# A change to a kernel

A Trainium2 kernel in raw Bass. Each change is traced through the code before it is run; then its result is given, and at the end why.

## The inputs

From the reference program:

~~~python
D_MODEL = 1024
BATCH = 1
SEQ = 256
DEPTH = 2
CHUNK = 64
N_MIXERS = 2
N_ATTN_LAYERS = (DEPTH + 1) // 2
N_REC_LAYERS = DEPTH // 2
N_HEADS = 16
HEAD_DIM = D_MODEL // N_HEADS
LEFT_CHUNKS = 8
BAND_CHUNKS = LEFT_CHUNKS + 1
BAND = BAND_CHUNKS * CHUNK
MAX_REL_DIST = 128
N_REL = 2 * MAX_REL_DIST + 1
NEG_INF = -1e30
D_RNN = D_MODEL
N_RG_BLOCKS = 8
RG_BLOCK = D_RNN // N_RG_BLOCKS
CONV_WIDTH = 4
RG_C = 8.0
D_FF = 4 * D_MODEL
RMS_EPS = 1e-6
N_A = DEPTH // 2
N_B = DEPTH - N_A
PLE_DIM = 256
RWKV_HEAD = 64
RWKV_HEADS = D_MODEL // RWKV_HEAD
DECAY_LORA = 64
ICLR_LORA = 64
GN_EPS = 64e-5
DIFF_HEAD = 64
DIFF_HEADS = D_MODEL // (2 * DIFF_HEAD)
ROPE_DIMS = DIFF_HEAD // 4
ROPE_THETA = 500000.0
Q_BLOCK = 128
NORM_EPS = 1e-6
SUBLN_EPS = 1e-5
_drawn_inputs = setup_inputs
def setup_inputs(seed=0):
    out = dict(first_inputs(seed))
    for name, value in second_inputs(seed + 1).items():
        if name != "x":
            out[name + "_2"] = value
    return out
def setup_inputs(seed=0):
    import zlib
    import numpy as np
    out = dict(_drawn_inputs(seed))
    spreads = {}
    factors = {'rec_b_ga': 8.0,
     'rec_b_gx': 8.0,
     'norm_post_2': 3.445,
     'a_lnx_g_2': 4.387,
     'a_lnx_b_2': 3.594,
     'kv_norm_2': 4.99,
     'b_subln_2': 6.981,
     'ple_norm_2': 3.707}
    for name, (base, spread) in spreads.items():
        noise = np.random.default_rng([zlib.crc32(name.encode()), seed]).standard_normal(out[name].shape)
        drawn = base * np.exp(spread * noise) if base else spread * noise
        out[name] = jnp.asarray(drawn.astype(out[name].dtype))
    for name, factor in factors.items():
        out[name] = (out[name] * factor).astype(out[name].dtype)
    return out
~~~

## The kernel

This version passes the check below. Parts that the changes do not touch are left out, as marked.

~~~python
from contextlib import ExitStack
import numpy as np
import concourse.bass as bass
from concourse import mybir
ALU = mybir.AluOpType
ACT = mybir.ActivationFunctionType
F32 = mybir.dt.float32
F32R = mybir.dt.float32r
AX = mybir.AxisListType
P = 128
SEQ, D = 256, 1024
NT, KT = SEQ // P, D // P
HALF = 512
HEADS, HD = 16, 64
EPS = 1e-6
PIECE = 1024
RING = 8
W_QKV, W_O, W_MLP0, W_REC, W_RO, W_MLP1 = 0, 6, 8, 24, 29, 31
W_RKVG, W_OUT_A, W_PLE0, W_KVQG, W_OUT_B, W_PLE1, W_TILES = 47, 55, 57, 60, 68, 70, 73
REC = ["x0", "x1", "x2", "x3", "x4", "x5", "g0", "x6", "x7", "g1", "y0", "y1", "g2", "g3", "y2", "y3", "y4", "y5", "y6", "y7"]
# ... lines 21 to 28 stand in the diff
    SPLITS.append(SPLITS[-1] + (_m not in PLAIN_PIECES))
COLS = ["norm_mix0", "norm_mix1", "norm_mlp0", "norm_mlp1", "b_in_x", "b_in_y", "conv_w0", "conv_w1", "conv_w2",
        "conv_w3", "conv_b", "b_ga", "b_gx", "a_param", "norm_pre0", "norm_pre1", "kv_norm",
        "mu0", "mu1", "mu2", "mu3", "mu4", "mu5"]
# ... lines 33 to 36 left out
for _name, _n in (("ident", 128), ("tri_incl", 128), ("mask_x", 256), ("mask_a", 192), ("causal", 384),
# ... lines 38 to 67 left out
def build(nc, x, w, cols, rows, consts, relt, lora1, lora2, pT, lam, out):
    with ExitStack() as ctx:
        def sb(name, shape):
            return ctx.enter_context(nc.sbuf_tensor(name, shape, F32))
        def sem(name):
            return ctx.enter_context(nc.semaphore(name))
# ... lines 74 to 84 left out
        psum = ctx.enter_context(nc.psum_tensor("psum", [P, 8, HALF], F32))
        def C(name):
            a, n = CONSTS[name]
            return con[:, a:a + n]
# ... lines 89 to 117 left out
        S = 2048
        high_r = place_r("high_r", 12 * S, RING * PIECE)
        piece_landed = [sem(f"piece_landed{i}") for i in range(RING)]
        high_made, low_made, piece_used = sem("high_made"), sem("low_made"), sem("piece_used")
        x_landed = sem("x_landed")
        par_landed, con_landed = sem("par_landed"), sem("con_landed")
        row_landed = [sem(f"row_landed{i}") for i in range(5)]
        act_step, dve_step, pool_step = sem("act_step"), sem("dve_step"), sem("pool_step")
        stat_sum, stat_var, stat_root, rstd_ready = sem("stat_sum"), sem("stat_var"), sem("stat_root"), sem("rstd_ready")
        h_ready = sem("h_ready")
        xg_high, xg_low = sem("xg_high"), sem("xg_low")
        first_low = sem("first_low")
        tp_filled = sem("tp_filled")
        tp_act, tp_dve = sem("tp_act"), sem("tp_dve")
        out_stored = sem("out_stored")
        N_STATS = 12
        STAT = {i: n + 1 for n, i in enumerate((0, 1, 3, 6, 8, 9))}
        ss, var, root, rstd = little(2 * N_STATS), little(2 * N_STATS), little(2 * N_STATS), little(2 * N_STATS)
# ... lines 136 to 152 left out
        def hold_clock(bank, n, square=None):
            sq = ident if square is None else square
            for _ in range(n):
                nc.tensor.matmul(psum[:, bank, 0:P], sq, sq, start=True, stop=True)
        def pe_transposes(pe, inst, src, ready=None, blocks=range(4)):
# ... lines 158 to 168 left out
        def pe_transposes_of_tile(pe, inst, src, t, ready=None):
# ... lines 170 to 189 left out
        def evacuate_pair(eng, inst, i, dst, b):
# ... lines 191 to 193 left out
            if i % 2 == 0:
                nc.scalar.copy(dd, filling(g)).then_inc(tp_act, 1)
# ... lines 196 to 199 left out
        def evacuate(eng, inst, b, dst, gain=None):
# ... lines 201 to 249 left out
        qkv_act, qkv_dve = sem("qkv_act"), sem("qkv_dve")
        sc_done, sc_read, mx_ready, exp_done, pt_filled, pt_copied, pv_done, o_ready = (
            sem(n) for n in ("sc_done", "sc_read", "mx_ready", "exp_done", "pt_filled", "pt_copied", "pv_done", "o_ready"))
        bias_ready = [sem(f"bias_ready{i}") for i in range(2)]
        z_relu, zz_ready, z_high, z_low = sem("z_relu"), sem("zz_ready"), sem("z_high"), sem("z_low")
        mask_set = sem("mask_set")
        ones_set = sem("ones_set")
        x_read, y_read, xc_ready, gates_read, og_high, og_low = (
            sem(n) for n in ("x_read", "y_read", "xc_ready", "gates_read", "og_high", "og_low"))
        scan_done, cb_ready = sem("scan_done"), sem("cb_ready")
        xn_ready, pad_zero, decay_ready, decay_part, m2_ready, m_ready, g_ready = (
            sem(n) for n in ("xn_ready", "pad_zero", "decay_ready", "decay_part", "m2_ready", "m_ready", "g_ready"))
        lor_landed, lam_landed = sem("lor_landed"), sem("lam_landed")
        mix_ready, lora_filled, lora_out, lora2_filled, lora2_read, sig_ready, cum_filled, cum_prev, decays, last_filled, last_read = (
            sem(n) for n in ("mix_ready", "lora_filled", "lora_out", "lora2_filled", "lora2_read", "sig_ready",
                             "cum_filled", "cum_prev", "decays", "last_filled", "last_read"))
        proj_act, proj_dve, kk_raw, kk_sq, kk_var, kk_root, kk_unit, k_ready, beta_kap, khat, bonus = (
            sem(n) for n in ("proj_act", "proj_dve", "kk_raw", "kk_sq", "kk_var", "kk_root", "kk_unit", "k_ready",
                             "beta_kap", "khat", "bonus"))
        hg_ready, h_tile0 = sem("hg_ready"), sem("h_tile0")
        part_sq, part_gain, h_half, gate_gain = sem("part_sq"), sem("part_gain"), sem("h_half"), sem("gate_gain")
        core_filled, core_dve, core_act, core_pool = ([sem(f"{n}{b}") for b in range(2)] for n in
                                                      ("core_filled", "core_dve", "core_act", "core_pool"))
        state_filled, state_ready, ys_filled, y_sq, y_var, y_root, y_ready, bv_ready, y_cent = (
            sem(n) for n in ("state_filled", "state_ready", "ys_filled", "y_sq", "y_var", "y_root", "y_ready",
                             "bv_ready", "y_cent"))
        r_ready = sem("r_ready")
        ys_taken = sem("ys_taken")
        gate_act, ge_ready = sem("gate_act"), sem("ge_ready")
        kv_act, kv_dve, roped, lam_sum, lam_exp, comb_ready, o_act, o_sq, o_var, o_root, od_ready, o_taken, rd_ready, b_scaled = (
            sem(n) for n in ("kv_act", "kv_dve", "roped", "lam_sum", "lam_exp", "comb_ready", "o_act", "o_sq", "o_var",
                             "o_root", "od_ready", "o_taken", "rd_ready", "b_scaled"))
        lam_done, w2_part = sem("lam_done"), sem("w2_part")
        a_ready = sem("a_ready")
        gate_pass, h_token, xb_high_made, xb_low_made = (sem(n) for n in ("gate_pass", "h_token", "xb_high_made", "xb_low_made"))
        tail_sq, tail_var, tail_root = sem("tail_sq"), sem("tail_var"), sem("tail_root")
        qn, kn, vn = (view(i * S, NT, D) for i in (0, 1, 2))
        qT, kT = view(3 * S, KT, SEQ), view(4 * S, KT, SEQ)
        ones = view(0, P)
        on = view(5 * S, NT, D)
        bias = view(6 * S, HEADS, 384)
# ... lines 291 to 293 left out
        XH, XL, XBH, XBL = (shaped(place_r(name, at * S, S), (KT, SEQ)) for name, at in
                            (("x_high", 10), ("x_low", 11), ("xb_high", 6), ("xb_low", 7)))
        xT2, xTb2 = (XH, XL), (XBH, XBL)
        table_spot = little(1)
        def junk_at(i):
            return view((5 if i < 6 else 8) * S, NT, D)
        nmx = little(2 * 2 * HEADS).rearrange("p (h t) -> p h t", t=2)
        sums = little(2 * 2 * HEADS).rearrange("p (h t) -> p h t", t=2)
        rsum = little(2 * 2 * HEADS).rearrange("p (h t) -> p h t", t=2)
# ... lines 303 to 310 stand in the diff
        zh, zl = (shaped(place_r(name, at * S, S), (2, 4, SEQ)) for name, at in (("zz_high", 1), ("zz_low", 2)))
        def used_piece(eng, m):
            eng.wait_ge(piece_used, m + 1)
        def used(eng, n):
            used_piece(eng, 4 * n + 3)
        def piece_ready(pe, m):
            if m in PLAIN_PIECES:
# ... lines 318 to 326 left out
        def pe_piece(pe, n, i, bank, lhs):
            m = 4 * n + i
            for t in range(NT):
# ... lines 330 to 336 stand in the diff
                    for q, (a, b) in enumerate(pairs):
                        ins = nc.tensor.matmul(psum[:, bank + t, :], a, b, start=(k == 0 and q == 0),
                                               stop=(k == KT - 1 and q == len(pairs) - 1))
            ins.then_inc(piece_used, 1)
        def pe_piece_of_tile(pe, n, i, bank, lhs, t):
            m = 4 * n + i
            tt = slice(t * P, (t + 1) * P)
            for j in range(2):
                k = 2 * i + j
                pairs = parts([x_[:, k, tt] for x_ in lhs], (high(m, 2, HALF)[:, j, :], low(m, 2, HALF)[:, j, :]))
                for q, (a, b) in enumerate(pairs):
                    ins = nc.tensor.matmul(psum[:, bank + t, :], a, b, start=(k == 0 and q == 0), stop=(k == KT - 1 and q == 2))
            return ins
        def pe_chunk(pe, n, c, lhs, banks_free, ready=None):
            for i in range(4):
# ... lines 352 to 356 left out
                pe_piece(pe, n, i, 2 * (c % 2), lhs)
# ... lines 358 to 384 left out
        xn5 = view(4 * S, NT, D)
# ... lines 386 to 388 left out
        WORK = 23040
        MN = view(10 * S, KT, 5, 64)
        M_OF, N_OF = {1: 3, 2: 0}, {0: 1, 1: 4, 2: 2}
        GR = 8
        U = [view(WORK + 4096 * b, GR, 5, HD) for b in range(2)]
        OFF = [view(WORK + 4096 * b + 2560, 2, GR, HD) for b in range(2)]
        WU = [view(WORK + 4096 * b + 2560, GR, P) for b in range(2)]
        XX = [view(WORK + 4096 * b + 3584, GR, HD) for b in range(2)]
        HF = KT // 2
        Sg = [[None] + [view(at + 256 * g, HF, 64) for g in range(3)] for at in (WORK + 8192, WORK)]
        stmp = [view(at + 768, HF, 64) for at in (WORK + 8192, WORK)]
        STATE_BANK, YS_BANKS = [3, 4], [(3, 7), (5, 6)]
        xg = view(9 * S, KT, SEQ)
# ... lines 402 to 406 left out
        ge = view(5 * S, NT, D)
        pss = [little(4).rearrange("p (c t) -> p c t", c=2) for _ in range(4)]
        posted = view(6 * S, NT, D)
# ... lines 410 to 412 left out
        mixture = {"k": xm[0], "w": view(4 * S, KT, SEQ), "a": view(5 * S, KT, SEQ), "v": xm[0], "r": xm[1], "g": xg}
        hg = view(7 * S, NT, D)
# ... lines 415 to 417 left out
        def part_added(m, t, c):
            return (h_ready, 2 * m + 2) if (t, c) == (1, 1) else (h_tile0, 3 * m + 2 * t + c + 1)
        DVE_AT = {s_: i for i, s_ in enumerate(["x0", "x1", 1, 2, 3, 4, 5, 6, 7, 8, 9, 10, 11])}
# ... lines 421 to 426 stand in the diff
        ORDER.append((11, 1))
        def slot(fi, hh, t):
            return 4 * hh + 2 * fi + t
        def core_wait(eng, sems, table, pp, b, step):
            eng.wait_ge(sems[b], pp * len(table) + table[step] + 1)
        kD, vD, qD, gD = (view(i * S, NT, D) for i in (0, 1, 2, 3))
        kDT, qDT, oD, oD2 = view(4 * S, KT, SEQ), view(5 * S, KT, SEQ), view(6 * S, NT, D), view(7 * S, NT, D)
# ... lines 434 to 436 left out
        lamb = view(9 * S + 1536, 4, 64)
        lamp = view(9 * S + 1792, 2, 64)
        lams, lame, nlam = little(2), little(2), little(1)
# ... lines 440 to 447 stand in the diff
        LAM0 = 0.8 - 0.6 * float(np.exp(-0.3))
        rd = [little(4).rearrange("p (c t) -> p c t", c=2) for _ in range(2)]
        def mlp_order():
# ... lines 451 to 459 left out
        def project_act(act, c):
            dst, half = QKV[c]
            used(act, W_QKV + c)
            nc.scalar.activation(dst[:, 0, half * HALF:(half + 1) * HALF], psum[:, QKV_BANK[c], :], ACT.Copy,
                                 scale=rstd[:, 0:1]).then_inc(qkv_act, 1)
        def project_dve(dve, c):
            dst, half = QKV[c]
            used(dve, W_QKV + c)
            nc.vector.tensor_scalar(dst[:, 1, half * HALF:(half + 1) * HALF], psum[:, QKV_BANK[c] + 1, :],
                                    rstd[:, 1:2], None, ALU.mult).then_inc(qkv_dve, 1)
        def attention_act(act, split_until):
            for hh in range(HEADS + 1):
# ... lines 472 to 484 left out
                if hh >= 1:
# ... lines 486 to 489 left out
                    nc.scalar.copy(sbuf_pt[:, g % 2, :], psum[:, 6 + g % 2, 0:384]).then_inc(pt_copied, 1)
# ... lines 491 to 504 left out
        def head_outputs(dve, settle, g):
# ... lines 506 to 508 left out
            dst = on[:, :, 4 * g * HD:(4 * g + 4) * HD].rearrange("p t (h d) -> p h t d", d=HD)
            src = psum[:, O_BANK[g], :].rearrange("p (h t d) -> p h t d", t=NT, d=HD)
# ... lines 511 to 599 left out
        def _(pool):
# ... lines 601 to 615 left out
            def load_row(r):
                pool.dma_start(row[:, r % 5, :], bass.AP(rows.tensor, r * D, [[0, P], [1, D]])).then_inc(row_landed[r % 5], 16)
# ... lines 618 to 653 left out
            nc.gpsimd.tensor_tensor(bonus_v.rearrange("p t (h d) -> p t h d", d=HD), vN.rearrange("p t (h d) -> p t h d", d=HD),
                                    bon.unsqueeze(3).broadcast_to([P, NT, HEADS, HD]), ALU.mult).then_inc(bv_ready, 1)
            for pp in range(GROUPS):
                for b in range(2):
# ... lines 658 to 663 stand in the diff
                    pool.wait_ge(row_landed[lb % 5], 16 * (lb // 5 + 1))
                    nc.gpsimd.tensor_tensor(bonus_v, bonus_v, row[:, lb % 5, :].unsqueeze(1).broadcast_to([P, NT, D]),
                                            ALU.add).then_inc(bv_ready, 1)
            for i in range(4):
                u = slice(2 * i, 2 * i + 2)
                pool.wait_ge(xg_high, i + 1)
                nc.gpsimd.tensor_tensor(XBL[:, u, :], xg[:, u, :], read(XBH[:, u, :]), ALU.subtract).then_inc(xg_low, 1)
            low_until(4 * W_PLE0)
            used(pool, W_RKVG + 7)
# ... lines 673 to 677 left out
            cosb = C("cos").rearrange("p (t f) -> p t f", t=NT).unsqueeze(2).broadcast_to([P, NT, 8, 8])
            sinb = C("sin").rearrange("p (t f) -> p t f", t=NT).unsqueeze(2).broadcast_to([P, NT, 8, 8])
# ... lines 680 to 719 left out
        def _(act):
            engines["act"] = act
            steps = [0]
            def settle(ins):
                steps[0] += 1
                ins.then_inc(act_step, 1)
                act.wait_ge(act_step, steps[0])
            def moments(i, src=h, tiles_ready=None):
# ... lines 728 to 733 left out
                nc.scalar.activation(root[:, 2 * i:2 * i + 2], var[:, 2 * i:2 * i + 2], ACT.Sqrt).then_inc(stat_root, 1)
            made = [0]
            LAST = 4 * W_TILES
            def split_until(until):
                for m in range(made[0], min(until, LAST)):
                    if m not in PLAIN_PIECES:
# ... lines 740 to 742 left out
                        nc.scalar.copy(high(m), raw(m)).then_inc(high_made, 1)
# ... lines 744 to 777 left out
            def tail_roots(i, n, t, done):
                act.wait_ge(tail_var, done)
                nc.scalar.activation(of_tile(root, i, n, t), of_tile(var, i, n, t), ACT.Sqrt).then_inc(tail_root, 1)
# ... lines 781 to 841 left out
            def og_high_part(i):
                act.wait_ge(o_ready, 5 + i)
                u = slice(2 * i, 2 * i + 2)
                nc.scalar.copy(XBH[:, u, :], og[:, u, :]).then_inc(og_high, 1)
# ... lines 846 to 872 left out
            def projected(c, dst):
                used(act, W_RKVG + c)
                nc.scalar.copy(dst[:, :, (c % 2) * HALF:(c % 2 + 1) * HALF], pair_out(c)).then_inc(proj_act, 1)
# ... lines 876 to 885 left out
            nc.scalar.copy(lt[0:64, 1, :], psum[0:64, 5, 0:SEQ]).then_inc(lora_out, 1)
# ... lines 887 to 903 left out
            nc.scalar.copy(pc.rearrange("p f g -> p (f g)"), psum[:, 4, 0:32]).then_inc(last_read, 1)
            act.wait_ge(bonus, 2)
            projected(4, vN)
            for n, (inst, slots) in enumerate(TF):
# ... lines 908 to 915 left out
            def y_deviation(half):
                act.wait_ge(y_var, half + 1)
                u = slice(8 * half, 8 * half + 8)
# ... lines 919 to 924 stand in the diff
                        y_square(0)
                        y_deviation(0)
                    f0, B = 4 * pp + 2 * b, 4 * b
                    core_wait(act, core_filled, PE_AT, pp, b, s_)
                    eight = lambda k: psum[:, B + k, :].rearrange("p (q n) -> p q n", q=GR)
                    if s_ == 2:
                        act.wait_ge(core_pool[b], pp + 1)
                        nc.scalar.copy(U[b][:, :, 1, :], eight(1))
                        ins = nc.scalar.copy(U[b][:, :, 3, :], eight(3))
                    elif s_ == 3:
                        nc.scalar.copy(U[b][:, :, 1, :], eight(1))
                        ins = nc.scalar.copy(XX[b], eight(2))
                    elif s_ == 4:
                        ins = nc.scalar.copy(XX[b], eight(2))
                    elif s_ in (6, 8):
                        ins = nc.scalar.copy(XX[b], eight(1))
                    elif s_ == 10:
                        ins = nc.scalar.activation(WU[b][:, 0:4, :], psum[:, B + 1, :].rearrange("p (q n) -> p q n", q=4),
# ... lines 943 to 949 left out
                    if pp == 1 and b == 1 and s_ in (2, 4, 6, 8):
                        u = slice(2 * (s_ // 2 - 1), 2 * (s_ // 2))
                        nc.scalar.copy(XBH[:, u, :], xg[:, u, :]).then_inc(xg_high, 1)
            core_wait(act, core_filled, PE_AT, GROUPS - 1, 0, 11)
            core_wait(act, core_filled, PE_AT, GROUPS - 1, 1, 11)
# ... lines 955 to 967 left out
            def post_root(i):
                act.wait_ge(stat_var, STAT[i])
                nc.scalar.activation(root[:, 2 * i:2 * i + 2], var[:, 2 * i:2 * i + 2], ACT.Sqrt).then_inc(stat_root, 1)
# ... lines 971 to 981 left out
            def embed(i, tile, e_n, T):
# ... lines 983 to 992 left out
                for t in range(NT):
# ... lines 994 to 997 left out
                    nc.scalar.activation(ge[:, t, HALF:D], psum[:, 6 + t, :], ACT.Sigmoid).then_inc(gate_act, 1)
# ... lines 999 to 1022 left out
            def kvqg_act(c):
                dst, j = KVQG[c]
# ... lines 1025 to 1038 left out
            def heads_square(g):
                act.wait_ge(pv_done, HEADS + 4 * g + 4)
                dst = oD2[:, :, g * HALF:(g + 1) * HALF].rearrange("p t (h d) -> p h t d", d=P)
                src = psum[:, 2:4, :].rearrange("p b (h t d) -> p (b h) t d", h=2, t=NT)
                nc.scalar.activation(dst, src, ACT.Square).then_inc(o_sq, 1)
# ... lines 1044 to 1047 left out
            for hh in range(HEADS + 2):
# ... lines 1049 to 1068 left out
                if hh < HEADS:
                    act.wait_ge(mx_ready, HEADS + hh + 1)
# ... lines 1071 to 1080 left out
                if hh >= 3 and hh % 2 == 1:
                    g = (hh - 3) // 2
                    act.wait_ge(pt_filled, HEADS + g + 1)
                    if g >= 2:
                        act.wait_ge(pv_done, HEADS + g - 1)
                    nc.scalar.copy(pt2[:, g % 2, :], psum[:, 6 + g % 2, 0:384]).then_inc(pt_copied, 1)
# ... lines 1087 to 1094 left out
        def _(dve):
            engines["dve"] = dve
            steps = [0]
            def settle(ins):
                steps[0] += 1
                ins.then_inc(dve_step, 1)
                dve.wait_ge(dve_step, steps[0])
            def rms(i, n=D, eps=EPS):
# ... lines 1103 to 1106 left out
                nc.vector.reciprocal(rstd[:, 2 * i:2 * i + 2], root[:, 2 * i:2 * i + 2]).then_inc(rstd_ready, 1)
# ... lines 1108 to 1180 left out
            for t in range(NT):
# ... lines 1182 to 1186 left out
                nc.vector.tensor_scalar(var[:, k], ss[:, k], 1.0 / D, EPS, ALU.mult, ALU.add).then_inc(tail_var, 1)
# ... lines 1188 to 1190 left out
                nc.vector.tensor_scalar(xn[:, t, :], h[:, t, :], rstd[:, k], None, ALU.mult).then_inc(xn_ready, 1)
# ... lines 1192 to 1257 left out
            r4 = rstd[:, 8:10]
            for t in range(NT):
                for c in range(2):
                    hl = slice(c * HALF, (c + 1) * HALF)
                    add_part(t, c)
                    dve.wait_ge(*part_added(1, t, c))
                    nc.vector.tensor_tensor(hg[:, t, hl], h[:, t, hl], nf[:, hl], ALU.mult).then_inc(hg_ready, 1)
                dve.wait_ge(tail_sq, 4 + 4 * t + 4)
# ... lines 1266 to 1280 stand in the diff
                if name == "v":
                    used(dve, W_RKVG + 1)
                if name == "g":
# ... lines 1284 to 1306 left out
            for i, (dst, name) in enumerate(((sg, "w0"), (aN, "a0"))):
                r_ = row_of(name)
                dve.wait_ge(lora2_filled, i + 1)
                nc.vector.tensor_tensor(dst, four_banks, r_.unsqueeze(1).broadcast_to([P, NT, D]), ALU.add).then_inc(lora2_read, 1)
# ... lines 1311 to 1357 left out
            def first_state(half):
                for b in range(2):
                    core_wait(dve, core_act, ACT_AT, half, b, 11)
                    core_wait(dve, core_dve, DVE_AT, half, b, 11)
# ... lines 1362 to 1364 left out
            def next_state(half, g):
                dve.wait_ge(state_filled, 2 * half + g)
                src = psum[:, STATE_BANK[half], 256 * (g - 1):256 * g].rearrange("p (f n) -> p f n", f=HF)
                settle(nc.vector.tensor_tensor(stmp[half], src, MN[:, half * HF:(half + 1) * HF, N_OF[g], :], ALU.add))
                nc.vector.tensor_tensor(Sg[half][g + 1], stmp[half], pcg(half, g), ALU.mult).then_inc(state_ready, 1)
            def take_outputs(half, par):
                dve.wait_ge(ys_filled, half + 1)
                for t, r_ in ((0, slice(64, P)), (1, slice(0, P))):
                    part = yN[r_, t, half * HALF:(half + 1) * HALF].rearrange("p (f c d) -> p f c d", c=2, d=HD)[:, :, par]
                    src = psum[r_, YS_BANKS[half][par], 256 * t:256 * t + 256].rearrange("p (f d) -> p f d", f=HF)
# ... lines 1375 to 1398 left out
            for pp in range(GROUPS):
                for s_, b in ORDER:
                    f0, B = 4 * pp + 2 * b, 4 * b
                    if pp == 1 and b == 1 and s_ == 1:
                        first_state(0)
                    if pp == 1 and b == 0:
# ... lines 1405 to 1411 left out
                    core_wait(dve, core_filled, PE_AT, pp, b, s_)
                    eight = lambda k: psum[:, B + k, :].rearrange("p (q n) -> p q n", q=GR)
                    Z = U[b][:, :, 0, :]
                    if isinstance(s_, str):
                        fi = int(s_[1])
                        mk = C("mask_x").unsqueeze(1).broadcast_to([P, NT, 4 * HD])
                        for hh in range(2):
                            q = slot(fi, hh, 0)
                            ins = nc.vector.tensor_tensor(U[b][:, q:q + 2, 1:5, :].rearrange("p t a n -> p t (a n)"),
# ... lines 1421 to 1430 stand in the diff
                        dve.wait_ge(core_pool[b], pp + 1)
                        ins = nc.vector.tensor_tensor(Z, eight(0), Z, ALU.add)
                    elif s_ == 4:
                        ins = nc.vector.tensor_tensor(Z, eight(3), Z, ALU.add)
# ... lines 1435 to 1440 left out
                    elif s_ == 10:
                        ins = nc.vector.tensor_scalar(WU[b][:, 4:8, :], psum[:, B + 2, :].rearrange("p (q n) -> p q n", q=4),
                                                      -1.0, None, ALU.mult)
                    else:
                        nc.vector.tensor_copy(MN[:, f0:f0 + 2, 3:5, :].rearrange("p f g i -> p f (g i)"),
                                              psum[:, B + 3, 0:256].rearrange("p (f n) -> p f n", f=2))
                        for c, src in enumerate((psum[:, B + 1, 0:256], psum[:, B + 3, 256:512])):
# ... lines 1448 to 1451 left out
                    ins.then_inc(core_dve[b], 1)
# ... lines 1453 to 1472 left out
            def add_normed(i, e):
# ... lines 1474 to 1476 left out
                nc.vector.tensor_scalar(var[:, rows2], ss[:, rows2], 1.0 / D, EPS, ALU.mult, ALU.add).then_inc(stat_var, 1)
                dve.wait_ge(stat_root, STAT[i])
                nc.vector.reciprocal(rstd[:, rows2], root[:, rows2]).then_inc(rstd_ready, 1)
# ... lines 1480 to 1498 left out
            def embed_dve(i, e_n, T, name):
# ... lines 1500 to 1507 left out
                for t in range(NT):
                    k = slice(2 * i + t, 2 * i + t + 1)
                    dve.wait_ge(gate_act, 3 * e_n + 2 + t)
                    nc.vector.tensor_tensor(ge[:, t, HALF:D], psum[:, 2 + t, :], ge[:, t, HALF:D], ALU.mult).then_inc(ge_ready, 1)
# ... lines 1512 to 1515 left out
                    nc.vector.tensor_scalar(var[:, k], ss[:, k], 1.0 / D, EPS, ALU.mult, ALU.add).then_inc(tail_var, 1)
# ... lines 1517 to 1542 left out
            def kvqg_dve(c):
                dst, j = KVQG[c]
# ... lines 1545 to 1557 left out
            def heads_norm(g):
# ... lines 1559 to 1561 left out
                dst = oD[:, :, hl].rearrange("p t (h d) -> p h t d", d=P)
                src = psum[:, 2:4, :].rearrange("p b (h t d) -> p (b h) t d", h=2, t=NT)
                per_head = rs_y[:, :, u].rearrange("p t h -> p h t").unsqueeze(3).broadcast_to([P, 4, NT, P])
                nc.vector.tensor_tensor(dst, src, per_head, ALU.mult).then_inc(o_taken, 1)
# ... lines 1566 to 1571 left out
            for hh in range(HEADS + 1):
                if hh < HEADS:
                    dve.wait_ge(sc_done, HEADS + hh + 1)
                    if hh >= 4:
                        dve.wait_ge(pt_filled, HEADS + hh // 2 - 1)
                    buf = sd[:, hh % 4, :]
                    nc.vector.scalar_tensor_tensor(out=buf, in0=psum[:, 4 + hh % 2, 0:384], scalar=HD ** -0.5,
                                                   in1=C("causal"), op0=ALU.mult, op1=ALU.add).then_inc(sc_read, 1)
                    dve.wait_ge(sc_read, HEADS + hh + 1)
                    nc.vector.tensor_reduce(nmx[:, hh, 1:2], buf[:, 0:256], AX.X, ALU.max, negate=True)
                    nc.vector.tensor_reduce(nmx[:, hh, 0:1], buf[:, 256:384], AX.X, ALU.max, negate=True).then_inc(mx_ready, 1)
                if hh >= 2 and hh % 2 == 0:
                    g = hh // 2 - 1
                    dve.wait_ge(exp_done, HEADS + 2 * g + 2)
                    if g >= 2:
                        dve.wait_ge(comb_ready, g - 1)
                    nc.vector.reciprocal(rd[g % 2], sums[:, 2 * g:2 * g + 2, :]).then_inc(rd_ready, 1)
# ... lines 1589 to 1608 left out
        def _(pe):
# ... lines 1610 to 1614 left out
            hold_clock(0, 14)
# ... lines 1616 to 1618 left out
            def qkv_piece(c, i):
                piece_ready(pe, 4 * (W_QKV + c) + i)
                pe_piece(pe, W_QKV + c, i, QKV_BANK[c], xT2)
            for c in range(2):
                for i in range(4):
                    if c == 0:
                        transposed(pe, T_H0)(i)
                    qkv_piece(c, i)
            qkv_out(1)
            for i in range(4):
                qkv_piece(2, i)
                if i == 0:
                    for b in range(2):
                        pe_transpose_pair(pe, T_Q, b, qn, b)
                if i == 1:
# ... lines 1634 to 1640 stand in the diff
                    if hh >= 2:
                        pe.wait_ge(sc_read, hh - 1)
                    p0, f = HD * (hh % 2), hh // 2
# ... lines 1644 to 1650 left out
                if hh < 8:
                    for n in range(FILLED[hh], FILLED[hh + 1]):
                        if n % 4 == 0:
                            qkv_out((2, 3, 5)[n // 4])
                        qkv_piece(3 + n // 4, n % 4)
# ... lines 1656 to 1682 left out
            for t in range(NT):
                if t == 1:
                    hold_clock(0, 6)
                pe.wait_ge(xn_ready, t + 1)
# ... lines 1687 to 1718 left out
            pe_chunk(pe, W_RO + 1, 1, xTb2, lambda pe, c: pe.wait_ge(y_read, 4), lambda i: pe.wait_ge(og_low, i + 1))
            pe_transposes(pe, T_H3, h, h_halves(pe, 3))
            mlp_pe(pe, 1, T_H3)
            for t in range(NT):
                if t == 1:
                    hold_clock(0, 16)
                pe.wait_ge(xn_ready, NT + t + 1)
# ... lines 1726 to 1824 left out
            for pp in range(GROUPS):
                for s_, b in ORDER:
                    f0, B = 4 * pp + 2 * b, 4 * b
                    dve_did = lambda st, p_=pp: core_wait(pe, core_dve, DVE_AT, p_, b, st)
                    act_did = lambda st, p_=pp: core_wait(pe, core_act, ACT_AT, p_, b, st)
# ... lines 1830 to 1846 left out
                    if isinstance(s_, str):
                        fi = int(s_[1])
                        f = f0 + fi
                        if fi == 0 and pp > 0:
                            dve_did(11, pp - 1)
                            act_did(11, pp - 1)
                        for t in range(NT):
                            for k, left in enumerate((bT, khT)):
                                for hh, c in CORNERS:
                                    hr = here[hh]
                                    ins = nc.tensor.matmul(psum[here[c], B + 2 * hh + fi, 256 * t + P * k:256 * t + P * k + P],
                                                           left[hr, f, tok(t, c)], KR[hr, f, :, tok(t, c)], start=True, stop=True)
                    elif s_ == 1:
                        dve_did("x0")
                        for fi in range(2):
                            for t in range(NT):
                                for hh, c in CORNERS:
                                    n = HD * (2 * fi + t)
                                    ins = nc.tensor.matmul(psum[here[c], B + 2 * hh, n:n + HD], KR[here[hh], f0 + fi, 0, tok(t, c)],
# ... lines 1866 to 1871 stand in the diff
                    elif s_ == 3:
                        dve_did(2)
                        act_did(2)
                        pe.wait_ge(core_pool[b], pp + 1)
# ... lines 1876 to 1883 left out
                    elif s_ == 5:
                        dve_did(4)
                        act_did(4)
# ... lines 1887 to 1892 stand in the diff
                        dve_did(s_ - 1)
                        act_did(s_ - 1)
                        ins = both(0, X_, U1)
                    elif s_ == 10:
                        dve_did(9)
                        for fi, hh, t, q in many:
                            for w_, rhs in enumerate((lambda c: kap[here[c], t, head(fi, hh)], lambda c: u[here[c], q, 3, :])):
                                for c in range(2):
                                    n = P * (q % 4) + HD * w_
                                    ins = nc.tensor.matmul(psum[here[c], B + 1 + q // 4, n:n + HD], z_(q, c), rhs(c),
                                                           start=True, stop=True)
                    else:
                        act_did(10)
                        dve_did(10)
                        if pp == 1:
                            pe.wait_ge(ys_taken, 2)
                        for fi in range(2):
                            f = f0 + fi
                            for t in range(NT):
# ... lines 1912 to 1925 left out
                                for hh, c in CORNERS:
                                    q = slot(fi, hh, t)
                                    n = (256 if c else 0) + P * fi + HD * t
                                    nc.tensor.matmul(psum[here[hh], B + 1 + 2 * c, n:n + HD], wu[here[c], q, 0:64], u[here[c], q, 2, :],
                                                     start=True, stop=True)
                                for hh in range(2):
                                    q = slot(fi, hh, t)
                                    for c in range(2):
                                        o = psum[here[c], B, 256 * t + HD * (2 * fi + hh):256 * t + HD * (2 * fi + hh) + HD]
                                        nc.tensor.matmul(o, u[here[c], q, 4, :], vN[here[c], t, head(fi, hh)], start=True, stop=False)
                                        ins = nc.tensor.matmul(o, u[here[c], q, 2, :], wu[here[c], q, 64:128], start=False, stop=True)
                    ins.then_inc(core_filled[b], 1)
                    if pp == 1 and b == 1 and s_ in (4, 5):
                        state_step(0, s_ - 3)
                    if pp == 1 and b == 1 and s_ == 6:
                        state_outputs(0)
            def core_done(b):
                core_wait(pe, core_dve, DVE_AT, GROUPS - 1, b, 11)
                core_wait(pe, core_act, ACT_AT, GROUPS - 1, b, 11)
            def gate_piece(j, i):
# ... lines 1946 to 1954 stand in the diff
            state_step(1, 1)
            gate_piece(0, 1)
            state_step(1, 2)
# ... lines 1958 to 1964 left out
            def embed_pe(tile, e_n, T):
                pe.wait_ge(lor_landed, 48 + 16 * e_n)
                hold_clock(4, 3)
# ... lines 1968 to 2013 left out
            hold_clock(0, 14)
            pe_transposes_of_tile(pe, T_H7, h, 1, token_ready(1))
            def kvqg_out(n):
                pe.wait_ge(kv_act, n)
                pe.wait_ge(kv_dve, min(n, 6))
            def kvqg_piece(c, i):
                piece_ready(pe, 4 * (W_KVQG + c) + i)
                pe_piece(pe, W_KVQG + c, i, KVQG_BANK[c], KVQG_X[c])
            for c in range(2):
                for i in range(4):
# ... lines 2024 to 2027 left out
                    kvqg_piece(c, i)
            kvqg_out(1)
            for i in range(4):
                kvqg_piece(2, i)
                if i == 1:
# ... lines 2033 to 2041 stand in the diff
                    if hh >= 2:
                        pe.wait_ge(sc_read, HEADS + hh - 1)
                    p0, f = HD * (hh % 2), hh // 2
                    q, k = qDT[p0:p0 + HD, f, :], kDT[p0:p0 + HD, f, :]
                    nc.tensor.matmul(psum[:, 4 + hh % 2, 0:256], q[:, P:2 * P], k, start=True, stop=True)
                    nc.tensor.matmul(psum[:, 4 + hh % 2, 256:384], q[:, 0:P], k[:, 0:P], start=True, stop=True).then_inc(sc_done, 1)
                if hh in PAIR_AT2:
                    i, which, b = PAIR_AT2[hh]
                    kvqg_out(4 + which)
                    pe.wait_ge(roped, 3 + which)
                    pe_transpose_pair(pe, T_QB, i, (kD, qD)[which], b)
                if hh < HEADS:
                    for n in range(FILLED2[hh], FILLED2[hh + 1]):
                        if n % 4 == 0:
                            kvqg_out((2, 3, 5, 6, 7)[n // 4])
                        kvqg_piece(3 + n // 4, n % 4)
                if hh == 5:
                    kvqg_out(4)
# ... lines 2060 to 2064 left out
                if hh in PV_AT2:
                    g = PV_AT2[hh]
                    pe.wait_ge(pt_copied, HEADS + g + 1)
# ... lines 2068 to 2073 left out
                if 3 <= hh < HEADS + 3 and hh % 2 == 1:
                    g = (hh - 3) // 2
                    if hh == HEADS + 1:
                        pe.wait_ge(sc_read, 2 * HEADS)
                        pe.wait_ge(od_ready, 1)
                        pe_transposes(pe, T_OB, oD, blocks=(0, 1))
                    if g >= 2:
                        pe.wait_ge(pt_copied, HEADS + g - 1)
# ... lines 2082 to 2130 left out
    both = np.stack([gates, gates], 1).transpose(4, 0, 1, 2, 3, 5).reshape(P, 4096)
# ... lines 2132 to 2186 left out
~~~

## The check

Each version is built for the chip and then run in the instruction-level simulator with its race detector on. The run must end, and the outputs must be finite and agree with the reference within bounds. A version can fail by a data race, a semaphore race, a deadlock, NaN or inf, wrong values, a read of memory that it has not written, or a refusal by the build. The simulator fills memory that was never written with NaN and refuses most reads of bytes that still belong to an earlier tile.

## Change 1, to the kernel above

~~~diff
--- before.py
+++ after.py
@@ -21,8 +21,7 @@
 REC_AT = {name: 4 * W_REC + i for i, name in enumerate(REC)}
 PLAIN = {W_RO, W_PLE0, W_PLE1} | set(range(W_RKVG, W_RKVG + 7))
 UNUSED_PIECES = {4 * n + i for n in (W_PLE0, W_PLE1) for i in (2, 3)}
-GATE_SPLIT = {4 * (W_RKVG + 6) + i for i in (1, 2, 3)}
-PLAIN_PIECES = {REC_AT[f"g{i}"] for i in range(4)} | {4 * n + i for n in PLAIN for i in range(4)} - GATE_SPLIT
+PLAIN_PIECES = {REC_AT[f"g{i}"] for i in range(4)} | {4 * n + i for n in PLAIN for i in range(4)}
 MLP_TILES = set(range(W_MLP0, W_MLP0 + 16)) | set(range(W_MLP1, W_MLP1 + 16))
 SPLITS = [0]
 for _m in range(4 * W_TILES):
@@ -303,8 +302,8 @@
         QKV = [(qn, 0), (kn, 0), (vn, 0), (qn, 1), (kn, 1), (vn, 1)]
         QKV_BANK = [0, 2, 0, 2, 0, 0]
         O_BANK = [2, 3, 0, 1]
-        FILL = [2, 1, 1, 2, 2, 2, 1, 1]
-        FILLED = [sum(FILL[:hh]) for hh in range(len(FILL) + 1)]
+        FILL = [1, 1, 1, 2, 2, 2, 1, 1]
+        FILLED = [1 + sum(FILL[:hh]) for hh in range(len(FILL) + 1)]
         TILE_AT = {2: 3, 4: 4, 7: 5}
         PAIR_AT = {4: (0, 0, 2), 5: (1, 0, 3), 6: (2, 1, 2), 7: (3, 1, 3)}
         zr, zz = view(0, 4, SEQ), view(1024, 4, SEQ)
@@ -330,7 +329,7 @@
                 tt = slice(t * P, (t + 1) * P)
                 for j in range(2):
                     k = 2 * i + j
-                    if m in PLAIN_PIECES:
+                    if n in PLAIN:
                         pairs = ((lhs[:, k, tt], raw(m, 2, HALF)[:, j, :]),)
                     else:
                         pairs = parts([x_[:, k, tt] for x_ in lhs], (high(m, 2, HALF)[:, j, :], low(m, 2, HALF)[:, j, :]))
@@ -421,6 +420,8 @@
         ACT_AT = {s_: i for i, s_ in enumerate([2, 3, 4, 6, 8, 10, 11])}
         PE_AT = {s_: i for i, s_ in enumerate(["x0", "x1"] + list(range(1, 12)))}
         GROUPS = 2
+        off_raw, off_made = ([sem(f"{n}{b}") for b in range(2)] for n in ("off_raw", "off_made"))
+        raw_blocks = lambda B: psum[:, B:B + 4:2, 0:256].rearrange("p h (q n) -> p h q n", q=4)
         ORDER = [("x0", 0), ("x1", 0), (1, 0), ("x0", 1), ("x1", 1)]
         for _s in range(2, 12):
             ORDER += [(_s, 0), (_s - 1, 1)]
@@ -440,8 +441,8 @@
         KVQG = [(kD, 0), (qD, 0), (vD, 0), (kD, 1), (qD, 1), (vD, 1), (gD, 0), (gD, 1)]
         KVQG_BANK = [0, 2, 0, 2, 0, 0, 0, 0]
         KVQG_X = [xTb2, xT2, xTb2, xTb2, xT2, xTb2, xT2, xT2]
-        FILL2 = [2, 1, 1, 2, 2, 2, 1, 1, 1, 1, 1, 1, 1, 1, 1, 1]
-        FILLED2 = [sum(FILL2[:hh]) for hh in range(HEADS + 1)]
+        FILL2 = [0, 1, 1, 2, 2, 2, 1, 1, 1, 1, 1, 1, 1, 1, 1, 1]
+        FILLED2 = [2 + sum(FILL2[:hh]) for hh in range(HEADS + 1)]
         TILE_AT2 = {2: 3, 4: 4, 7: 5, 11: 6, 15: 7}
         PAIR_AT2 = {5: (0, 0, 2), 6: (1, 0, 3), 7: (2, 1, 2), 8: (3, 1, 3)}
         PV_AT2 = {2 * g + 5 + (g >= 4): g for g in range(8)}
@@ -658,6 +659,11 @@
                     core_wait(pool, core_dve, DVE_AT, pp, b, "x1")
                     nc.gpsimd.tensor_tensor(U[b][:, :, 0, :], U[b][:, :, 1, :], C("eye2").unsqueeze(1).broadcast_to([P, GR, HD]),
                                             ALU.add).then_inc(core_pool[b], 1)
+                    pool.wait_ge(off_raw[b], pp + 1)
+                    for m in range(2):
+                        mk = C("mask_a")[:, (m + 1) * HD:(m + 2) * HD].unsqueeze(1).broadcast_to([P, GR, HD])
+                        ins = nc.gpsimd.tensor_tensor(OFF[b][:, m], OFF[b][:, 1], mk, ALU.mult)
+                    ins.then_inc(off_made[b], 1)
                 if pp == 0:
                     lb = ROWS.index("lnx_b")
                     pool.wait_ge(bv_ready, 1)
@@ -919,6 +925,9 @@
                 nc.scalar.activation(rt_y[:, :, u], vr_y[:, :, u], ACT.Sqrt).then_inc(y_root, 1)
             for pp in range(GROUPS):
                 for s_, b in ORDER:
+                    if s_ == 1:
+                        core_wait(act, core_filled, PE_AT, pp, b, 1)
+                        nc.scalar.copy(OFF[b][:, 1].rearrange("p (h q) n -> p h q n", h=2), raw_blocks(4 * b)).then_inc(off_raw[b], 1)
                     if s_ not in ACT_AT:
                         continue
                     if pp == 1 and s_ == 11 and b == 0:
@@ -1266,15 +1275,14 @@
                 tail_sum(1, 4, t)
                 tail_sum(2, 5, t)
                 k4, k5 = slice(8 + t, 9 + t), slice(10 + t, 11 + t)
+                nc.vector.tensor_scalar(var[:, k5], ss[:, k5], 1.0 / D, None, ALU.mult)
                 settle(nc.vector.tensor_scalar(var[:, k4], ss[:, k4], 1.0 / D, EPS, ALU.mult, ALU.add))
-                settle(nc.vector.reciprocal(var[:, k5], var[:, k4]))
-                settle(nc.vector.tensor_tensor(var[:, k5], var[:, k5], ss[:, k5], ALU.mult))
-                nc.vector.tensor_scalar(var[:, k5], var[:, k5], 1.0 / D, EPS, ALU.mult, ALU.add).then_inc(tail_var, 1)
+                nc.vector.scalar_tensor_tensor(out=var[:, k5], in0=var[:, k4], scalar=EPS, in1=var[:, k5], op0=ALU.mult,
+                                               op1=ALU.add).then_inc(tail_var, 1)
                 dve.wait_ge(tail_root, NT + t + 1)
                 settle(nc.vector.reciprocal(of_tile(rstd, 4, 2, t), of_tile(root, 4, 2, t)))
-                settle(nc.vector.tensor_tensor(ss[:, k4], rstd[:, k4], rstd[:, k5], ALU.mult))
                 dve.wait_ge(hg_ready, 2 * t + 2)
-                nc.vector.tensor_scalar(xn5[:, t, :], hg[:, t, :], ss[:, k4], None, ALU.mult).then_inc(xn_ready, 1)
+                nc.vector.tensor_scalar(xn5[:, t, :], hg[:, t, :], rstd[:, k5], None, ALU.mult).then_inc(xn_ready, 1)
             settle(nc.vector.memset(xTs[:, :, 0:1], 0.0))
             def mix(i):
                 name = MIXES[i]
@@ -1421,10 +1429,8 @@
                                                           psum[:, B + 2 * hh + fi, :].rearrange("p (t n) -> p t n", t=NT),
                                                           mk, ALU.mult)
                     elif s_ == 1:
-                        src = psum[:, B:B + 4:2, 0:256].rearrange("p h (q n) -> p h q n", q=4)
-                        for m, dst in enumerate((XX[b], OFF[b][:, 0], OFF[b][:, 1])):
-                            mk = C("mask_a")[:, m * HD:(m + 1) * HD].unsqueeze(1).unsqueeze(1).broadcast_to([P, 2, 4, HD])
-                            ins = nc.vector.tensor_tensor(dst.rearrange("p (h q) n -> p h q n", h=2), src, mk, ALU.mult)
+                        mk = C("mask_a")[:, 0:HD].unsqueeze(1).unsqueeze(1).broadcast_to([P, 2, 4, HD])
+                        ins = nc.vector.tensor_tensor(XX[b].rearrange("p (h q) n -> p h q n", h=2), raw_blocks(B), mk, ALU.mult)
                     elif s_ == 2:
                         ins = nc.vector.tensor_copy(XX[b], eight(2))
                     elif s_ == 3:
@@ -1634,7 +1640,7 @@
                     qkv_out(2)
                     for b in range(2):
                         pe_transpose_pair(pe, T_Q, 2 + b, kn, b)
-            hold_clock(4, 3)
+            qkv_piece(3, 0)
             bank_out(pe, 4 * T_Q + 3)
             for hh in range(HEADS + 3):
                 if hh < HEADS:
@@ -1866,6 +1872,7 @@
                                                            bT[here[hh], f0 + fi, tok(t, c)], start=True, stop=True)
                     elif s_ == 2:
                         dve_did(1)
+                        pe.wait_ge(off_raw[b], pp + 1)
                         both(1, X_, U1)
                         both(2, U1, X_)
                         ins = both(3, lambda fi, hh, t, q, c: u[here[c], q, 3, :], V_)
@@ -1887,6 +1894,7 @@
                         ins = both(0, X_, Z_)
                     elif s_ in (6, 8):
                         dve_did(s_ - 1)
+                        pe.wait_ge(off_made[b], pp + 1)
                         both(1, Z_, lambda fi, hh, t, q, c: C("eye2")[here[c], :])
                         ins = both(2, lambda fi, hh, t, q, c: o_[here[c], (s_ - 6) // 2, q, :], Z_)
                     elif s_ in (7, 9):
@@ -1946,9 +1954,9 @@
                 if j == 0:
                     mixed("g")(i)
                 piece_ready(pe, 4 * (W_RKVG + 6 + j) + i)
-                if (j, i) != (0, 0):
+                if j == 1:
                     pe.wait_ge(xg_low, i + 1)
-                pe_piece(pe, W_RKVG + 6 + j, i, 2 * j, xTb2 if (j, i) != (0, 0) else xg)
+                pe_piece(pe, W_RKVG + 6 + j, i, 2 * j, xTb2 if j == 1 else xg)
             core_done(0)
             gate_piece(0, 0)
             core_done(1)
@@ -2033,9 +2041,12 @@
                     pe.wait_ge(roped, 1)
                     for b in range(2):
                         pe_transpose_pair(pe, T_KB, b, kD, b)
+            kvqg_out(2)
+            kvqg_piece(3, 0)
             pe.wait_ge(roped, 2)
             for b in range(2):
                 pe_transpose_pair(pe, T_KB, 2 + b, qD, b)
+            kvqg_piece(3, 1)
             bank_out(pe, 4 * T_KB + 3)
             for hh in range(HEADS + 5):
                 if hh < HEADS:
~~~

### Trace

1. Hunks in order.
 - `GATE_SPLIT` goes: pieces 1..3 of tile `W_RKVG + 6` become plain, and `SPLITS` shifts.
 - `FILL`/`FILLED` start at 1.
 - `pe_piece` tests `n in PLAIN`.
 - New semaphores `off_raw[b]`, `off_made[b]` and view `raw_blocks` (banks B, B+2, columns 0:256).
 - `FILLED2` starts at 2.
 - Pool builds `OFF[b]` from a raw copy, which ACT writes into `OFF[b][:, 1]` at step 1.
 - DVE norm algebra for `k4`, `k5`.
 - DVE step 1 writes only `XX[b]`.
 - PE: `hold_clock(4, 3)` becomes `qkv_piece(3, 0)`, waits are added at steps 2 and 6/8, the gate operands become `xg`, and `kvqg_piece(3, 0)` and `(3, 1)` are issued earlier.

2. Plain pieces. `PLAIN` holds `W_RKVG .. W_RKVG+6`, `W_RO`, `W_PLE0` and `W_PLE1`. Does `n in PLAIN` disagree with `PLAIN_PIECES` anywhere? Only the four REC "g" pieces, at `REC_AT` positions in tiles 24..28. Among the printed `pe_piece` calls are those on QKV, gate and KVQG tiles; none is on a REC tile. For tile 53 the tests agree for i = 0..3.

3. Gate operands. The plain branch indexes `lhs[:, k, tt]`, so it needs a tensor. For j = 0 `xg` is passed at every i; for j = 1 the tuple `xTb2` meets the split branch, since tile 54 is not in `PLAIN`. `mixed("g")(i)` still precedes each j = 0 piece. The dropped `xg_low` wait covered `XBH`/`XBL`, which j = 0 no longer reads; j = 1 keeps it, and Pool raises `xg_low` only after `xg_high`.

4. Does the longer life of `xg` matter? PE now reads k = 6, 7 at 9S+1536..9S+2047, where `lamb` and `lamp` also live. Pool has `used(pool, W_RKVG + 7)` before its later work, a wait beyond gate piece 3. The lambda load's line is left out, so no finding rests on it.

5. QKV fill. Old `FILLED` = 0, 2, 3, 4, ...; new = 1, 2, 3, 4, .... At hh = 0 the loop issues only n = 1, and n = 0 went before the loop, so each piece is issued once. The skipped `qkv_out(2)` for n = 0 already stands before the kn transposes. Chunk 3 uses banks 2 and 3, last held by chunk 1, which that wait covers. Scores use banks 4 and 5, still behind `bank_out(pe, 4 * T_Q + 3)`. Piece index 12 needs ring slot 4, freed by piece 4. Whether ACT splits piece 12 without first waiting for score 0 stands in omitted lines.

6. KVQG fill. Old sum is 20; new is 2 + 18 = 20. `FILLED2` = 2, 2, 3, 4, 6, ...: hh = 0 issues none and hh = 1 issues n = 2. `kvqg_out(2)` is placed before piece (3, 0), whose banks 2, 3 belonged to chunk 1. The wait for `roped >= 2` moves behind piece 0 only and depends on neither piece by any printed line.

7. Norm. Before: `var5 = ss5/(D*var4) + EPS`, scale `rstd4*rstd5` = 1/sqrt(var4*var5) = 1/sqrt(ss5/D + EPS*var4). After: `var5 = ss5/D + EPS*var4`, scale `rstd5`. These are identical. `var4` is unchanged, so `r4` keeps its meaning. The first, unsettled write of `var5` is followed by a settled instruction; VectorE is a strict FIFO, and the wait on the later one follows both. `var4` is settled before `scalar_tensor_tensor` reads it. `ss5` is now read straight after `tail_sum(2, 5, t)`, whose closing settle is not printed. Another reader of `rstd[:, k5]` or the old product in `ss[:, k4]` is not visible.

8. OFF values. Old masks: XX gets 0:64, `OFF[0]` 64:128, `OFF[1]` 128:192. New Pool code: m = 0 uses 64:128 from raw into `OFF[0]`; m = 1 uses 128:192, in place in `OFF[1]`. The raw data is read by m = 0 before m = 1 overwrites it. Each Q7 core handles its own 16 partitions in sequence, so no partition crosses cores. Operands are all in SBUF, legal for GpSimd; the PSUM read is ACT's. Shapes are [P,2,4,64] for the copy and [P,8,64] for the products.

9. OFF write hazards. `OFF[b]` and `WU[b]` share offset 2560. For pp = 1, ACT waits `core_filled[b] >= 13 + 3 = 16`; PE finishes in program order, so the `wu` reads of step 11 in pp = 0 (count 13) are complete. For pp = 0 the count is 3, and earlier PE reads of the high ring under it are complete as well. `WU` writes at step 10 follow PE steps 6 and 8, the printed `o_` readers, both behind `off_made`.

10. Progress. ACT meets (1,0), (2,0), (1,1), (3,0), (2,1). PE step 2 of b = 0 waits `off_raw[0] >= pp + 1`, raised by the earlier ACT item. Pool for b = 0 waits that same value, then serves b = 1; `core_pool[1]` is first needed at (2,1), by which time PE has filled (1,0), and ACT raised its copy. PE at 6 waits `off_made[b]`, needing only Pool. Last trip: pp = 1, b = 1 raises both semaphores to 2, matching `pp + 1`. No cycle shows.

11. PSUM reuse. Step 2 rewrites bank B+2, read by both ACT's copy and DVE's mask: `dve_did(1)` and `off_raw` cover both. Bank B is rewritten later on the same queue.

12. Bank sharing. Are ACT's `raw_blocks(4 * b)` and DVE's `raw_blocks(B)` ordered with each other? Both wait only for `core_filled` step 1, and both read banks B and B+2 over all quadrants. The Trainium skill's PSUM page counts ScalarE-read with VectorE-read on one bank and quadrant as a collision on silicon, with wrong data. No line orders them. Neither access writes, however, so in ordinary data-race terms there is no conflict; whether the simulator's detector counts two reads is not something the code shows.

13. Weighing. Semaphore counts, values, slot reuse and fill totals close. The riskiest new access is the paired PSUM read of step 12. For bytes, `pe.wait_ge(off_raw[b], pp + 1)` beside `dve_did(1)` closes it against the next write; for bank collision nothing closes it. Unseen ACT split placement and the `tail_sum` settle are smaller risks. The expectation is a pass, with a bank conflict as the leading alternative.

Verdict before the run: it passes the check (chance of passing: 69 in 100).

### Result

The version failed with a data race.

~~~text
PsumBankConflict: PSUM bank conflict (core 0): Activation READ(psum) and the earlier DVE READ(psum) both use PSUM bank 0, partitions 0-31, and nothing orders them: the earlier instruction is DVE instruction #387 and engine Activation is only synchronized with DVE instructions through #384.
Prior Instruction I-3846 : DVE TensorTensor wait:S[core_filled0]>=3 out=[dt.float32@arena_set+26624:[[32800, 128], [1, 512]]] in=[dt.float32@psum_set:[[4096, 128], [1024, 2], [1, 256]], dt.float32@con_set+512:[[1186, 128], [0, 2], [0, 4], [1, 64]]] op=AluOpType.mult  update:S[core_dve0]++1
Current Instruction I-2493 : ACT TensorCopy wait:S[core_filled0]>=3 out=[dt.float32@arena_set+26112:[[32800, 128], [1, 512]]] in=[dt.float32@psum_set:[[4096, 128], [1024, 2], [1, 256]]]  update:S[off_raw0]++1
~~~

## Trying a fix

Step 12 found this. ACT's `raw_blocks(4 * b)` copy (I-2493) and DVE's mask product (I-3846) each wait only for `core_filled0` >= 3; bank 0 trips first. A repair can order the two reads. ACT can wait for DVE's step 1, already counted in `core_dve[b]`.

~~~diff
--- before.py
+++ after.py
@@ -928,4 +928,5 @@
                     if s_ == 1:
                         core_wait(act, core_filled, PE_AT, pp, b, 1)
+                        core_wait(act, core_dve, DVE_AT, pp, b, 1)
                         nc.scalar.copy(OFF[b][:, 1].rearrange("p (h q) n -> p h q n", h=2), raw_blocks(4 * b)).then_inc(off_raw[b], 1)
                     if s_ not in ACT_AT:
~~~

`DVE_AT[1]` is 2, so ACT waits for counts 3 and 16, after DVE's read of both banks, for either b. DVE's next read there follows PE step 2, which waits for `off_raw[b]`. DVE's step 1 needs no later ACT item by any printed line, so no cycle shows. The left-out DVE lines for pp = 1 and ACT's split placement for the KVQG pieces remain risks that the first fault may have hidden. Chance of passing: 80 in 100.

The patched version passed the check.

The run confirms that ordering ACT's copy after DVE's product cures the fault; the patched version was not run on a chip. The change stays whole, and only the overlap of these two reads is given up. The kept `core_filled` wait is redundant, since DVE's product already follows it. Making DVE wait for `off_raw[b]` is another place to mend. The passing run tested the hunks together, so none is proven alone.

## Why change 1 failed

The deciding rule is in the Trainium skill's PSUM page: two engines that access one bank and quadrant at the same time collide, read against read included. That page measured an error status and mostly wrong data for the readers, so the results on a chip could be wrong too if the reads overlap in time. Before the change DVE alone read these blocks at this step, for all three products, so its own queue kept the reads apart.

The trace in hindsight. Step 12 found the exact pair and both waits, wrote "No line orders them", and then discounted it: "in ordinary data-race terms there is no conflict". The check lists a data race without saying whether a bank conflict counts as one, but the PSUM page cited in the same step includes reads against reads. That was enough to treat the pair as a fault, and the run shows that the detector counts it. Step 13 kept an admitted unordered collision as the leading alternative to a pass, although one PE increment releases both engines.

Step 11 is right but covers only the next PE write: `dve_did(1)` and `off_raw` order PE behind each reader, never the readers against each other.

The recounted numbers hold: 3 and 16 for the semaphore, 20 for both KVQG fill totals, slot 4 for piece 12, and the norm algebra of step 7. No second fault showed: the patched version passed with one added wait.

To carry over. When part of a PSUM read moves from one engine to another, check that the two readers of the same bank and quadrant are ordered with each other. Waits on the same producer, and waits that hold back the next write, do not do this.
